# A change to a kernel

A Trainium2 kernel in raw Bass. Each change is traced through the code before it is run; then its result is given, and at the end why.

## The inputs

From the reference program:

~~~python
D_MODEL = 1024
BATCH = 1
SEQ = 256
DEPTH = 2
DEC_BATCH = 1
DEC_SEQ = 64
PAST_LEN = 256
CHUNK = 64
D_MIX = D_MODEL
CONV_DIM = D_MIX // 2
CONV_W = 3
GLA_HEADS = 4
GLA_DV = D_MIX - CONV_DIM
GLA_HEAD_V = GLA_DV // GLA_HEADS
GLA_HEAD_K = GLA_HEAD_V // 2
GLA_QK = GLA_HEADS * GLA_HEAD_K
GATE_RANK = 16
GATE_TEMP = 16.0
D_FF = 3584
N_EXPERTS = 8
TOP_K = 2
N_DENSE = (DEPTH + 1) // 2
N_MOE = DEPTH // 2
ALPHA = (2 * DEPTH) ** 0.25
BETA = (8 * DEPTH) ** -0.25
LN_EPS = 1e-5
IN_COLS = 3 * CONV_DIM + 2 * GLA_QK + 2 * GLA_DV + GATE_RANK
IN_SPLITS = (CONV_DIM, 2 * CONV_DIM, 3 * CONV_DIM, 3 * CONV_DIM + GLA_QK, 3 * CONV_DIM + 2 * GLA_QK,
             3 * CONV_DIM + 2 * GLA_QK + GLA_DV, 3 * CONV_DIM + 2 * GLA_QK + 2 * GLA_DV)
kernel_name = "hymba_conv_gla_deepnorm_stream_step"
_drawn_inputs = setup_inputs
def setup_inputs(seed: int = 0) -> dict:
    key = jax.random.key(seed)
    ks = jax.random.split(key, 24)
    f32 = jnp.float32
    def nrm(k, shape, scale):
        return jax.random.normal(k, shape, f32) * scale
    return {
        "x_prompt": nrm(ks[0], (BATCH, SEQ, D_MODEL), 1.0),
        "x_sample": nrm(ks[1], (DEC_BATCH, DEC_SEQ, D_MODEL), 1.0),
        "cache_conv": nrm(ks[2], (DEPTH, DEC_BATCH, CONV_W - 1, CONV_DIM), 1.0),
        "state_gla": nrm(ks[3], (DEPTH, DEC_BATCH, GLA_HEADS, GLA_HEAD_K, GLA_HEAD_V), 0.5),
        "ln_mix_g": 1.0 + nrm(ks[4], (DEPTH, D_MODEL), 0.02),
        "ln_mix_b": nrm(ks[5], (DEPTH, D_MODEL), 0.02),
        "w_in": nrm(ks[6], (DEPTH, D_MODEL, IN_COLS), D_MODEL ** -0.5),
        "w_alpha2": nrm(ks[7], (DEPTH, GATE_RANK, GLA_QK), GATE_RANK ** -0.5),
        "b_alpha": nrm(ks[8], (DEPTH, GLA_QK), 0.1),
        "conv_w": nrm(ks[9], (DEPTH, CONV_W, CONV_DIM), CONV_W ** -0.5),
        "gla_norm_g": 1.0 + nrm(ks[10], (DEPTH, GLA_HEAD_V), 0.02),
        "w_out": nrm(ks[11], (DEPTH, D_MIX, D_MODEL), BETA * D_MIX ** -0.5),
        "ln_ffn_g": 1.0 + nrm(ks[12], (DEPTH, D_MODEL), 0.02),
        "ln_ffn_b": nrm(ks[13], (DEPTH, D_MODEL), 0.02),
        "ffn_w_gate": nrm(ks[14], (N_DENSE, D_MODEL, D_FF), D_MODEL ** -0.5),
        "ffn_w_up": nrm(ks[15], (N_DENSE, D_MODEL, D_FF), D_MODEL ** -0.5),
        "ffn_w_down": nrm(ks[16], (N_DENSE, D_FF, D_MODEL), BETA * D_FF ** -0.5),
        "moe_router": nrm(ks[17], (N_MOE, D_MODEL, N_EXPERTS), D_MODEL ** -0.5),
        "moe_w_gate": nrm(ks[18], (N_MOE, N_EXPERTS, D_MODEL, D_FF), D_MODEL ** -0.5),
        "moe_w_up": nrm(ks[19], (N_MOE, N_EXPERTS, D_MODEL, D_FF), D_MODEL ** -0.5),
        "moe_w_down": nrm(ks[20], (N_MOE, N_EXPERTS, D_FF, D_MODEL), BETA * D_FF ** -0.5),
    }
def setup_inputs(seed=0):
    import zlib
    import numpy as np
    out = dict(_drawn_inputs(seed))
    spreads = {}
    factors = {'gla_norm_g': 6.596}
    for name, (base, spread) in spreads.items():
        noise = np.random.default_rng([zlib.crc32(name.encode()), seed]).standard_normal(out[name].shape)
        drawn = base * np.exp(spread * noise) if base else spread * noise
        out[name] = jnp.asarray(drawn.astype(out[name].dtype))
    for name, factor in factors.items():
        out[name] = (out[name] * factor).astype(out[name].dtype)
    return out
~~~

## The kernel

This version passes the check below. Parts that the changes do not touch are left out, as marked.

~~~python
from contextlib import ExitStack
import concourse.bass as bass
from concourse import mybir
F32 = mybir.dt.float32
F32R = mybir.dt.float32r
I32 = mybir.dt.int32
ALU = mybir.AluOpType
ACT = mybir.ActivationFunctionType
AXX = mybir.AxisListType.X
P = 128
UNIT = 2048
RAW = 6
# ... lines 13 to 16 left out
def hybrid_stream_step(nc, x_prompt, x_sample, cache_conv, state_gla, ln_mix_g, ln_mix_b, w_in, w_alpha2,
# ... lines 18 to 20 left out
    DEPTH, D, IN_COLS = w_in.shape
    SEQ, DEC = x_prompt.shape[1], x_sample.shape[1]
    T = SEQ + DEC
    _, _, HEADS, DK, DV = state_gla.shape
    CONV_W, CONV = conv_w.shape[1:]
    RANK = w_alpha2.shape[1]
    F = ffn_w_gate.shape[2]
    E = moe_router.shape[2]
    ALPHA = (2 * DEPTH) ** 0.25
    GATE_TEMP = 16.0
    CHUNK = 64
    KT = D // P
    TT = -(-T // P)
    TOK = [min(P, T - P * t) for t in range(TT)]
    NCH = T // CHUNK
    LAST = SEQ // CHUNK
    PAIRS = HEADS * DK // P
    VT = HEADS * DV // P
    CT = CONV // P
    FC = F // 512
# ... lines 41 to 49 left out
    TQ, TK, TV, TG = 0, 2, 4, 8
# ... lines 51 to 53 left out
    U_OUT = [12, 70]
# ... lines 55 to 83 left out
    PAIR, FINAL = pair_steps(False), pair_steps(True)
# ... lines 85 to 91 left out
    with ctx:
        def sb(name, shape, dt=F32):
            return ctx.enter_context(nc.sbuf_tensor(name, shape, dt))
        def sem(name):
            return ctx.enter_context(nc.semaphore(name))
        raw = sb("raw", [P, RAW * UNIT])
        whi = sb("whi", [P, SPLIT * UNIT], F32R)
        wlo = sb("wlo", [P, SPLIT * UNIT], F32R)
# ... lines 100 to 106 stand in the diff
        lower_e = sb("lower_e", [P, E, E])
        keep = sb("keep", [P, T])
        causal = sb("causal", [P, P], I32)
        cst = sb("cst", [P, 2])
        N_PRM = 4 * DEPTH * KT + DEPTH * PAIRS + DEPTH * CONV_W * CT + DEPTH + DEPTH * (CONV_W - 1) * CT
        prm = sb("prm", [P, N_PRM])
        LRC = 2 * RANK
# ... lines 114 to 120 stand in the diff
        sq_sum = u_mem[:, 3 * T:4 * T]
        more_no = sb("more_no", [P, ROOM, SRC])
        exp_no = sb("exp_no", [P, SRC])
        item_no = sb("item_no", [P, SLOTS])
        rstd = sb("rstd", [P, T])
# ... lines 126 to 138 left out
        proj = sbm("proj", [P, 24, T])
# ... lines 140 to 181 left out
        xt_hi = sbx(rows_a, "xt_hi", [P, TT, D], F32R)
        xt_lo = sbx(rows_a, "xt_lo", [P, TT, D], F32R)
# ... lines 184 to 187 left out
        acc_hi = sbl("acc_hi", [P, TT, D], F32R)
        acc_lo = sbl("acc_lo", [P, TT, D], F32R)
        acc_s = ExitStack()
        acc = sbx(acc_s, "acc", [P, TT, D])
# ... lines 192 to 203 left out
        pick = sbl("pick", [P, TT, 2, P], F32R)
        gT_hi = sbl("gT_hi", [P, TT * P], F32R)
        gT_lo = sbl("gT_lo", [P, TT * P], F32R)
        ident_r = sbl("ident_r", [P, P], F32R)
# ... lines 208 to 241 left out
        ys_sum = sbl("ys_sum", [P, 1])
# ... lines 243 to 249 left out
        ps = [ctx.enter_context(nc.psum_tensor(f"ps{b}", [P, 512], F32)) for b in range(8)]
        raw_landed = [sem(f"raw_landed{r}") for r in range(RAW)]
        hi_ready, lo_ready, unit_used = sem("hi_ready"), sem("lo_ready"), sem("unit_used")
        prm_landed, small_landed, state_landed, half_landed = (sem(n) for n in (
            "prm_landed", "small_landed", "state_landed", "half_landed"))
        x_landed = [sem(f"x_landed{t}") for t in range(TT)]
        const_step, const_ready = sem("const_step"), sem("const_ready")
        lr_split = sem("lr_split")
        prm_turned, prm_ready, x_turned = sem("prm_turned"), sem("prm_ready"), sem("x_turned")
        x_ready, xh_ready, xl_ready = sem("x_ready"), sem("xh_ready"), sem("xl_ready")
        tile_done = sem("tile_done")
        summed, sq_summed, squared, mean_done, msq_done, mean_sq, var_step, ln_var, rstd_ready, centered, scaled = (
            sem(n) for n in ("summed", "sq_summed", "squared", "mean_done", "msq_done", "mean_sq", "var_step", "ln_var",
                             "rstd_ready", "centered", "scaled"))
        by_layer = lambda name: [sem(f"{name}{l}") for l in range(DEPTH)]
# ... lines 265 to 269 left out
            "ds_done", "st_step", "o_done", "o_read", "o_sq", "ms_done", "ms_act", "og_step"))
        silu_done, cv_step, y_conv, rows_ready, rows_turned, rowsT_ready, yh_ready, yl_ready, r_ready = (
# ... lines 272 to 278 stand in the diff
        pick_ready, xg_hi_ready, gb_landed = sem("pick_ready"), sem("xg_hi_ready"), sem("gb_landed")
        job_done, job_read, m_silu, m_hid, hT_hi_ready = (sem(n) for n in (
            "job_done", "job_read", "m_silu", "m_hid", "hT_hi_ready"))
        ys_ready, ys_done, ys_hi_ready, ys_lo_ready = (sem(n) for n in (
            "ys_ready", "ys_done", "ys_hi_ready", "ys_lo_ready"))
        y_parked, last_parked, rows_known, acc_ready, combined, acc_hi_ready, acc_lo_ready = (sem(n) for n in (
            "y_parked", "last_parked", "rows_known", "acc_ready", "combined", "acc_hi_ready",
            "acc_lo_ready"))
        y_fetched = [[sem(f"y_fetched{m}_{t}") for t in range(TT)] for m in range(2)]
        gT_hi_ready = sem("gT_hi_ready")
        r_tok, sum_ready, mean_tok, mean_ready, sq_tok, ln_tok, rs_ready, z_ready = (sem(n) for n in (
            "r_tok", "sum_ready", "mean_tok", "mean_ready", "sq_tok", "ln_tok", "rs_ready", "z_ready"))
        y_ready, y_stored, stored = sem("y_ready"), sem("y_stored"), sem("stored")
# ... lines 292 to 300 left out
        LAYER_STORES = 2 + 2 * PAIRS
        GD_Q, GD_KD = 7, 8
# ... lines 303 to 309 stand in the diff
        SMALL_LOADS = 4
        GATHERS = KT // 2
        OUT_BANKS = [(0, 1), (2, 3), (6, 7)]
# ... lines 313 to 327 left out
        def _(sp):
            def load(n, src, a, i=None, per=0):
                if n >= RAW:
                    sp.wait_ge(lo_ready, upto(2 * (n - RAW + 1), i, 2 * per))
                sp.dma_start(slot(raw, n, RAW, a), src).then_inc(raw_landed[n % RAW], 16)
# ... lines 333 to 341 left out
            def parameters():
                row = 0
                for v, rows_of in ((ln_mix_g, "l (k p) -> (l k) p"), (ln_mix_b, "l (k p) -> (l k) p"),
# ... lines 345 to 347 left out
                    src = v if v is gla_norm_g else v.rearrange(rows_of, p=P)
                    sp.dma_start(prow[row:row + src.shape[0], :], src).then_inc(prm_landed, 16)
                    row += src.shape[0]
                sp.dma_start(w_lr[:], w_in[:, :, AL:AL + RANK].rearrange("l (k p) r -> p l k r", p=P)
                              ).then_inc(small_landed, 16)
# ... lines 353 to 359 stand in the diff
                        sp.dma_start(given[:, l, h, :], state_gla[l, 0, 2 * h:2 * h + 2].rearrange(
                            "a k v -> (a k) v")).then_inc(state_landed, 16)
            for t in range(TT):
                src = x_prompt[0, P * t:P * t + P, :] if t < TT - 1 else x_sample[0]
                sp.dma_start(x_in[0:TOK[t], t, :], src).then_inc(x_landed[t], 16)
            for h, landed in enumerate((half_landed, raw_landed[0])):
                k = slice(KT // 2 * h, KT // 2 * h + KT // 2)
                src = w_in[0, P * k.start:P * k.stop, IN_UNITS[0]:IN_UNITS[0] + 256]
                sp.dma_start(slot(raw, 0, RAW, KT)[:, k, :], src.rearrange("(k p) c -> p k c", p=P)).then_inc(landed, 16)
# ... lines 369 to 393 left out
            sp.wait_ge(xt_done, 2 * TT)
            for a, v in enumerate((ln_ffn_g, ln_ffn_b)):
                sp.dma_start(gb_rows[:, a, :], v[DEPTH - 1:DEPTH, :].to_broadcast([P, D])).then_inc(gb_landed, 16)
            sp.wait_ge(ctl_ready, 1)
# ... lines 398 to 404 left out
            for t in range(TT):
                for half in range(2):
                    cols = slice(D // 2 * half, D // 2 * half + D // 2)
                    sp.wait_ge(y_ready, 2 * t + half + 1)
                    dst = y_prompt[0, P * t:P * t + P, cols] if t < TT - 1 else y_sample[0, :, cols]
                    sp.dma_start(dst, y_out[0:TOK[t], t, cols]).then_inc(y_stored, 16)
            sp.wait_ge(y_stored, 16 * 2 * TT)
        @block.gpsimd
        def _(pool):
            done = 0
            def const(ins):
                nonlocal done
                done += 1
                ins.then_inc(const_step, 1)
                pool.wait_ge(const_step, done)
            const(pool.memset(ident[:], 0.0))
# ... lines 421 to 427 stand in the diff
            const(pool.memset(keep[:], 1.0))
            const(pool.memset(keep[:].rearrange("p (c t) -> p c t", t=CHUNK)[:, :, 0:1], 0.0))
            const(pool.affine_select(out=before[:], in_=ones[:], compare_op=ALU.is_gt, fill=0.0, base=0,
                                     pattern=[[1, P]], channel_multiplier=-1))
            const(pool.memset(lower_e[:], 1.0))
            const(pool.affine_select(out=lower_e[:], in_=lower_e[:], compare_op=ALU.is_gt, fill=0.0, base=0,
                                     pattern=[[1, E], [-1, E]], channel_multiplier=0))
            const(pool.iota(more_no[:], pattern=[[1, ROOM], [0, SRC]], base=0, channel_multiplier=0,
# ... lines 436 to 448 left out
            def add_bias(stage, o_b, scale):
                for k in range(KT):
                    pool.wait_ge(xl_ready, KT * (stage + 1) + k + 1)
                    at = o_b + KT * (stage // 2) + k
                    pool.tensor_scalar(x[:, k, :], x[:, k, :], prm[:, at:at + 1], scale, ALU.add, ALU.mult
                                       ).then_inc(x_ready, 1)
            def store(dst, src):
                pool.dma_start(dst, src).then_inc(stored, 16)
            for l in range(DEPTH):
# ... lines 458 to 465 left out
                if l == 0:
                    add_bias(0, o_mix_b, ALPHA)
                    fill = STATIC * P
# ... lines 469 to 474 stand in the diff
            def park(i, a, parked):
                pool.wait_ge(ys_ready, upto(2 * a + 3, i, 4))
                row = pool.snap(i * (2 * P) + a * P)
                pool.dma_start(y_park[bass.ds(row, P), :], ys[:]).then_inc(parked, 16)
            def fetch(m, y):
                for t in range(TT):
                    n = TOK[t]
# ... lines 482 to 497 left out
        def _(pe):
# ... lines 499 to 504 left out
            def two_tiles(n, wait_input, order=range(KT), hi=None, lo=None):
                for j, k in enumerate(order):
                    wait_input(j)
                    for half in range(2):
                        cols = slice(P * half, P * half + P)
# ... lines 510 to 518 left out
            def by_tile(n, a, half, hi=x_hi, lo=x_lo):
                cols = slice(P * half, P * half + P)
                return [(slot(whi, n, SPLIT, a)[:, k, cols], slot(wlo, n, SPLIT, a)[:, k, cols],
                         hi(k), lo(k)) for k in range(KT)]
            def keep_busy(n, bank=ps[7]):
                for _ in range(n):
                    pe.matmul(bank[:, 0:P], mean_d[:], mean_d[:], start=True, stop=True)
# ... lines 526 to 538 left out
            for k in range(X_EARLY, KT):
                pe.wait_ge(x_ready, k - X_EARLY + 1)
# ... lines 541 to 544 left out
            def first_input(j):
# ... lines 546 to 548 left out
                if j == X_EARLY:
                    pe.wait_ge(prm_landed, 16 * 8)
                    pe.wait_ge(const_ready, 1)
                    pe.wait_ge(x_ready, X_EARLY)
# ... lines 553 to 561 stand in the diff
                pe.matmul(ps[4][:, 0:T], mean_d[:], x[:, KT - 1, :], start=False, stop=True).then_inc(mean_done, 1)
                pe.wait_ge(squared, KT * (stage + 1))
                pe.matmul(ps[5][:, 0:T], mean_d[:], sq[:, (KT - 1) % 3, :], start=True, stop=False)
                pe.wait_ge(sq_summed, (KT - 1) * (stage + 1))
                pe.matmul(ps[5][:, 0:T], mean_d[:], sq_sum, start=False, stop=True).then_inc(msq_done, 1)
                keep_busy(BUSY["norm"], idle)
            def mixer(l):
# ... lines 569 to 573 left out
                def turn_kv():
# ... lines 575 to 582 left out
                    pe.wait_ge(proj_ready[l], TV + VT)
# ... lines 584 to 623 left out
                def outputs():
# ... lines 625 to 630 left out
                    for c in range(1, NCH):
                        cols = slice(CHUNK * c, CHUNK * c + CHUNK)
                        for h in range(HEADS):
                            r = slice(DK * (h % 2), DK * (h % 2) + DK)
                            s = given[r, l, h // 2, :] if c == LAST else state[r, h // 2, c, :]
                            mm = pe.matmul(ps[4 + h][:, cols], s, proj[r, TQ + h // 2, cols],
                                           start=False, stop=c == NCH - 1)
                            if c == NCH - 1:
                                mm.then_inc(o_done[l], 1)
# ... lines 640 to 652 stand in the diff
                    at = (l * KT + k) * LRC
                    pe.matmul(ps[4][:, 0:T], w_split[:, at:at + P], xh[:, k, :], start=k == 0, stop=False)
                    mm = pe.matmul(ps[4][:, 0:T], w_split[:, at:at + P], xl[:, k, :], start=False, stop=k == KT - 1)
# ... lines 656 to 658 left out
                for u in range(1, 12):
                    n = U_IN[l] + u
                    pe.wait_ge(lo_ready, 2 * (n + 1))
                    for half in range(2):
# ... lines 663 to 665 left out
                        mm.then_inc(unit_used, 2) if half else mm.then_inc(tile_done, 1)
                    if u in hooks:
                        hooks[u]()
                for u in range(UNITS_OUT):
# ... lines 670 to 674 left out
                    for half in range(2):
# ... lines 676 to 679 left out
                        mm.then_inc(unit_used, 2) if half else mm.then_inc(tile_done, 1)
                pe.wait_ge(rows_ready[l], 1)
                pe.transpose(ps[6][0:2 * (CONV_W - 1) * CT, 0:P], rows[:, :, :, :].rearrange("p a b c -> p (a b c)"),
                             ident[:]).then_inc(rows_turned[l], 1)
                norm(2 * l, lambda: pe.wait_ge(r_ready[l], KT))
            def dense_mixer():
                def chunk(c, last=False):
                    for j in range(4):
# ... lines 688 to 693 left out
                        for half in range(2):
                            bank = 2 * (j % 2) + half
                            if q == 0:
                                pe.wait_ge(d_added, upto(4 + bank + 1, c, 8))
# ... lines 698 to 700 left out
                            mm.then_inc(unit_used, 2) if half else mm.then_inc(tile_done, 1)
                    n = U_FFN + 4
                    pe.wait_ge(lo_ready, upto(2 * (n + 1), c, 2 * PER_CHUNK))
                    pe.wait_ge(d_added, upto(4, c, 8))
# ... lines 705 to 713 left out
                    mm.then_inc(unit_used, 2)
                    n = U_FFN + 5
                    pe.wait_ge(lo_ready, upto(2 * (n + 1), c, 2 * PER_CHUNK))
                    for m in range(4):
# ... lines 718 to 721 left out
                        mm.then_inc(unit_used, 2) if m == 3 else mm.then_inc(tile_done, 1)
                with pe.Fori(0, FC - 1) as c:
# ... lines 724 to 740 stand in the diff
                mm.then_inc(lg_turned, 1)
                keep_busy(BUSY["logits"], ps[0])
# ... lines 743 to 745 left out
                for t in range(1, TT):
                    pe.matmul(ps[1][:, E * t:E * TT], ones[:], sel_by(0, TT - t), start=False, stop=t == TT - 1)
                for t in range(TT):
# ... lines 749 to 754 stand in the diff
                    if g < 2:
                        pe.wait_ge(acc_ready, g + 1)
                    if g >= 2:
                        pe.wait_ge(job_read, g - 1)
                    gather(g, ps[6 + g % 2])
            def gather(g, bank):
                for kk in range(2):
# ... lines 762 to 769 stand in the diff
                unit, job = 0, GATHERS
                for part, c, half in steps:
                    a, fc = c // FC, c % FC
                    if first and (part, c, half) == ("gate", 1, 0):
                        pe.wait_ge(acc_ready, 2 * TT)
                    if part in ("gate", "up"):
                        n = U_MOE + unit
                        unit += 1
# ... lines 778 to 781 left out
                        bank = ps[2 * (c % 2) + (part == "up")]
                        for j in range(4):
# ... lines 784 to 791 left out
                            if j % 2:
                                mm.then_inc(unit_used, 1)
# ... lines 794 to 800 left out
                    elif part == "down":
# ... lines 802 to 807 left out
                        for j in range(2):
# ... lines 809 to 817 left out
                            mm.then_inc(unit_used, 1)
                    else:
                        bank = ps[6 + job % 2]
# ... lines 821 to 828 left out
                        elif part == "GT":
                            pe.wait_ge(rows_known, 2)
                            for t in range(TT):
                                mm = pe.transpose(bank[:, P * t:P * t + TOK[t]], pick_g[0:TOK[t], t, :],
                                                  ident[0:TOK[t], 0:TOK[t]])
                            mm.then_inc(job_done, 1)
                        else:
                            if c == 0:
                                pe.wait_ge(pick_ready, upto(2, i, 1))
                            gather(c, bank)
# ... lines 839 to 849 stand in the diff
                    if d:
                        kept(2)
                    for k in range(4):
                        for hT, ws in ((hT_hi, (whi, wlo)), (hT_lo, (whi,))):
                            for w in ws:
                                mm = pe.matmul(ps[4 + d][:], hT[:, (PC - 1) % 2, k, :],
                                               slot(w, n + k // 2, SPLIT, 2)[:, k % 2, cols],
                                               start=False, stop=k == 3 and hT is hT_lo)
# ... lines 858 to 864 stand in the diff
                pe.wait_ge(ys_lo_ready, 1)
                for t in range(TT):
# ... lines 867 to 875 stand in the diff
                    newest(1, t)
            turned = {}
# ... lines 878 to 881 left out
            pair(0, PAIR, first=True)
# ... lines 883 to 890 left out
        def _(act):
            def round_unit(n, i=None, per=0):
                act.wait_ge(raw_landed[n % RAW], upto(16 * (n // RAW + 1), i, 16 * (per // RAW)))
                if n < U_MOE:
                    if n >= SPLIT:
                        act.wait_ge(unit_used, upto(2 * (n - SPLIT + 1), i, 2 * per))
                    act.activation(flat(whi, n, SPLIT), flat(raw, n, RAW), ACT.Copy).then_inc(hi_ready, 2)
                    return
                for h in range(2):
                    act.wait_ge(unit_used, upto(2 * (n - SPLIT) + h + 1, i, 2 * per))
                    act.activation(part(whi, n, SPLIT, h), part(raw, n, RAW, h), ACT.Copy).then_inc(hi_ready, 1)
# ... lines 902 to 928 left out
            def norm(stage, o_b, split):
# ... lines 930 to 938 left out
                if split:
                    for k in range(KT):
                        act.wait_ge(scaled, KT * stage + k + 1)
                        act.activation(xh[:, k, :], x[:, k, :], ACT.Identity,
                                       bias=per_column(o_b, KT * (stage // 2) + k)).then_inc(xh_ready, 1)
# ... lines 944 to 950 left out
            def mixer(l):
# ... lines 952 to 954 left out
                def z():
                    for h in range(PAIRS):
                        act.wait_ge(z_done[l], h + 1)
                        act.activation(ga[:, h, :], ps[5 + h][:, 0:T], ACT.Identity,
                                       bias=per_column(o_ba, PAIRS * l + h)).then_inc(gate_act[l], 1)
                def softplus():
                    act.wait_ge(gate_dve[l], 1)
                    act.activation(gc, gc, ACT.Exp, scale=-1.0).then_inc(gate_act[l], 1)
                    act.wait_ge(gate_act[l], 3)
                    act.activation(gc, gc, ACT.Ln, bias=cst[:, 1:2]).then_inc(gate_act[l], 1)
                def exps():
                    act.wait_ge(gate_dve[l], 4)
                    act.activation(ga[:], gb, ACT.Exp, scale=1.0 / GATE_TEMP).then_inc(gate_act[l], 1)
                    act.activation(gc, gb, ACT.Exp, scale=-1.0 / GATE_TEMP).then_inc(gate_act[l], 1)
                def exp_rest():
                    act.wait_ge(gate_dve[l], 7)
                    act.activation(gc, gc, ACT.Exp, scale=1.0 / GATE_TEMP).then_inc(gate_act[l], 1)
                def read_v():
                    for t in range(2):
                        act.wait_ge(v_turned[l], t + 1)
                        act.activation(v_tok[:, t, :], ps[6 + t][:], ACT.Copy).then_inc(v_read[l], 1)
                def read_v_sample():
                    act.wait_ge(v_turned[l], 3)
                    act.activation(v_tok[0:DEC, TT - 1, :], ps[6][0:DEC, :], ACT.Copy).then_inc(v_read[l], 1)
                def silu():
                    act.wait_ge(proj_ready[l], TG + VT)
                    act.activation(proj[:, TG:TG + VT, :], proj[:, TG:TG + VT, :], ACT.Silu).then_inc(silu_done[l], 1)
                def squares():
                    act.preload_act_table_set(LOG_EXP)
                    act.wait_ge(o_done[l], HEADS)
                    for h in range(HEADS):
                        act.wait_ge(o_read[l], h + 1)
                        act.activation(proj[:, h, :], og[:, h, :], ACT.Square).then_inc(o_sq[l], 1)
# ... lines 988 to 994 stand in the diff
                        act.activation(proj[:, TV + h, :], proj[:, TV + h, :], ACT.Exp, scale=-0.5
                                       ).then_inc(ms_act[l], 1)
                def round_y(order):
                    def run():
                        for k in order:
# ... lines 1000 to 1003 left out
                            act.activation(y_hi(k), og_tile(k), ACT.Copy).then_inc(yh_ready[l], 1)
# ... lines 1005 to 1008 left out
                for u in range(12):
# ... lines 1010 to 1012 left out
                    for half in range(2):
                        if half:
                            act.wait_ge(unit_used, 2 * (n + 1))
# ... lines 1016 to 1033 left out
            def dense_mixer():
                def chunk(c, last=False):
# ... lines 1036 to 1061 left out
            def router():
                def kept(n):
# ... lines 1064 to 1066 left out
                    act.activation(acc[0:TOK[t], t, 512 * half:512 * half + 512], ps[XT_BANK[j]][0:TOK[t], :], ACT.Copy,
                                   scale=ALPHA).then_inc(acc_ready, 1)
# ... lines 1069 to 1083 left out
                act.activation(ident_r[:], ident[:], ACT.Copy).then_inc(ys_ready, 1)
# ... lines 1085 to 1087 left out
            def pair(i, steps, first=False):
                last = steps is FINAL
                unit, job = 0, GATHERS
                for part, c, half in steps:
                    if part in ("gate", "up", "down"):
                        n = U_MOE + unit
                        unit += 1
                        if not (first and unit == 1) and (not last or unit + AHEAD <= PER_PAIR):
                            round_unit(n + AHEAD, i, PER_PAIR)
                        if part == "gate" and half:
                            act.wait_ge(unit_used, upto(2 * (n + 1), i, 2 * PER_PAIR))
                            act.wait_ge(m_hid, upto(max(0, c - 1) + 1, i, PC))
                            act.activation(sg[:, c % 2, :], ps[2 * (c % 2)][:], ACT.Silu).then_inc(m_silu, 1)
                            if last and c == PC - 1:
                                act.preload_act_table_set(LOG_EXP)
# ... lines 1103 to 1109 stand in the diff
                                for d in range(2):
                                    act.wait_ge(ys_done, d + 1)
                                    act.activation(ys_hi[:, 512 * d:512 * d + 512], ps[4 + d][:], ACT.Copy,
                                                   accum_out=ys_sums[:, d:d + 1]).then_inc(ys_hi_ready, 1)
                                continue
                            act.wait_ge(unit_used, upto(2 * (n + 1), i, 2 * PER_PAIR))
# ... lines 1116 to 1120 left out
                    bank = ps[6 + job % 2]
# ... lines 1122 to 1126 left out
                    elif part == "GT":
                        act.activation(gT_hi[:, 0:T], bank[:, 0:T], ACT.Copy).then_inc(gT_hi_ready, 1)
                    else:
                        hi_of_pair(c, bank)
            def final_norm():
                act.wait_ge(mean_ready, 1)
                for t in range(TT):
                    n = TOK[t]
                    for d in range(2):
                        act.wait_ge(r_tok, TT * d + t + 1)
                        act.activation(hm[0:n, d, :], ps[OUT_BANKS[t][d]][0:n, :], ACT.Square,
                                       bias=neg_mean[0:n, t:t + 1], accum_out=sq_sums[0:n, t, d:d + 1]).then_inc(sq_tok, 1)
                    act.wait_ge(sq_tok, 3 * t + 2)
                    act.activation(eps_1[0:n, t:t + 1], sq_sums[0:n, t, 1:2], ACT.Identity, bias=cst[0:n, 0:1],
                                   scale=1.0 / D).then_inc(sq_tok, 1)
                    act.wait_ge(sq_tok, 3 * t + 3)
                    act.activation(rs_tok[0:n, t:t + 1], sq_sums[0:n, t, 0:1], ACT.Ln, bias=eps_1[0:n, t:t + 1],
                                   scale=1.0 / D).then_inc(ln_tok, 1)
# ... lines 1145 to 1160 left out
        def _(dve):
# ... lines 1162 to 1216 left out
            def norm(stage, o_g, o_b, split):
# ... lines 1218 to 1246 left out
            def mixer(l):
# ... lines 1248 to 1288 left out
                def state_chain():
# ... lines 1290 to 1302 left out
                    for c in range(1, LAST):
                        dve.wait_ge(st_step[l], done)
                        for h in range(PAIRS):
                            at = (c // 2) * 256 + DV * h
                            last = CHUNK * c + CHUNK - 1
# ... lines 1308 to 1400 left out
                for u in range(UNITS_OUT):
                    n = U_OUT[l] + u
                    rest_unit(n + AHEAD)
                    for half in range(2):
                        m = 2 * u + half
                        if half:
                            dve.wait_ge(unit_used, 2 * (n + 1))
                        else:
                            dve.wait_ge(tile_done, TD_OUT[l] + u + 1)
                        dve.scalar_tensor_tensor(out=x[:, m, :], in0=x[:, m, :], scalar=ALPHA, in1=ps[m % 4][:, 0:T],
                                                 op0=ALU.mult, op1=ALU.add).then_inc(r_ready[l], 1)
                        dve.wait_ge(r_ready[l], m + 1)
                        add_to_sums(2 * l, m)
                        if m:
                            add_to_squares(2 * l, m - 1)
                dve.wait_ge(r_ready[l], KT)
                norm(2 * l, o_mix_g, o_mix_b, l == 0)
            def dense_mixer():
                def chunk(c, last=False):
                    for j in range(PER_CHUNK):
# ... lines 1421 to 1423 left out
                        if j in (1, 3):
                            dve.wait_ge(d_hl, upto(2 * q, c, 4))
                            for half in range(2):
                                dve.wait_ge(d_silu, upto(2 * q + half + 1, c, 4))
                                if half:
                                    dve.wait_ge(unit_used, upto(2 * (n + 1), c, 2 * PER_CHUNK))
# ... lines 1430 to 1433 left out
                            for half in range(2):
                                dve.wait_ge(d_hh, upto(2 * q + half + 1, c, 4))
                                dve.tensor_tensor(hl[:, 2 * q + half, :], hid[:, half, :],
                                                  hh[:, 2 * q + half, :].bitcast(F32), ALU.subtract).then_inc(d_hl, 1)
                        elif j >= 4:
                            for m in range(4):
                                if m == 3 or j == 4 and not last:
                                    dve.wait_ge(unit_used, upto(2 * (n + 1), c, 2 * PER_CHUNK))
                                else:
                                    dve.wait_ge(tile_done, upto(TD_FFN + 4 + m + 1 + (3 if last and j == 5 else 0), c, TD_CHUNK))
# ... lines 1444 to 1459 left out
            def router():
                n = 0
                def xt_rest(first, end):
                    for m in range(first, end):
# ... lines 1464 to 1466 left out
                        cols = slice(512 * half, 512 * half + 512)
# ... lines 1468 to 1633 left out
            def pair(i, steps, step, first=False):
                last = steps is FINAL
                unit, job, turns = 0, GATHERS, 0
                for part, c, half in steps:
                    if part in ("gate", "up", "down"):
# ... lines 1639 to 1642 left out
                        if part == "up" and half:
                            dve.wait_ge(unit_used, upto(2 * (n + 1), i, 2 * PER_PAIR))
# ... lines 1645 to 1650 left out
                            if not last and c == 9:
                                make_pick(i + 1 if isinstance(i, int) else dve.snap(i + 1))
                            if last:
                                if 3 <= c < 3 + TT:
                                    combine(0, y_1, c - 3)
                                elif 9 <= c < 9 + TT:
                                    combine(1, y_2, c - 9)
# ... lines 1658 to 1665 stand in the diff
                    job += 1
                    if part == "T":
                        turns += 1
                        dve.wait_ge(hT_hi_ready, upto(turns, i, PC))
                        dve.tensor_tensor(hT_lo[:, c % 2, :, :].rearrange("p f s -> p (f s)"), bank[:],
                                          hT_hi[:, c % 2, :, :].rearrange("p f s -> p (f s)").bitcast(F32), ALU.subtract
# ... lines 1672 to 1679 left out
            def final_norm():
# ... lines 1681 to 1687 left out
                dve.tensor_reduce(ys_sum[:], ys_sums[:], AXX, ALU.add).then_inc(sum_ready, 1)
# ... lines 1689 to 1750 left out
~~~

## The check

Each version is built for the chip and then run in the instruction-level simulator with its race detector on. The run must end, and the outputs must be finite and agree with the reference within bounds. A version can fail by a data race, a semaphore race, a deadlock, NaN or inf, wrong values, a read of memory that it has not written, or a refusal by the build. The simulator fills memory that was never written with NaN and refuses most reads of bytes that still belong to an earlier tile. The race detector takes semaphore waits and drains, with what follows from them, as order. Queue order serves between TensorE's matmuls and transposes, except in the row-tile case below; on another engine it does not order a compute instruction's write after an earlier compute instruction's read, whatever the distance. It also counts as data races, when nothing orders them, two engines on one PSUM bank and 32-partition quadrant, reads included; two matmuls from different row tiles of one tiling mode into one bank and quadrant; and two Pool instructions in which different Q7 cores both read or both write the same 16 partitions, the cores being counted from each operand's start partition. A wait on an engine's compute instruction covers its earlier compute instructions. Most reads of SBUF or PSUM bytes last written under another tensor's name are refused, padding included.

## Change 1, to the kernel above

~~~diff
--- before.py
+++ after.py
@@ -100,7 +100,6 @@
         x = sb("x", [P, KT, T])
         ident = sb("ident", [P, P])
         mean_d = sb("mean_d", [P, P])
-        mean_v = sb("mean_v", [P, P])
         ones = sb("ones", [P, P])
         before = sb("before", [P, P])
         slot_no = sb("slot_no", [P, P])
@@ -114,7 +113,8 @@
         w_split = sb("w_split", [P, DEPTH * KT * LRC + P - LRC], F32R)
         w_parts = w_split[:, 0:DEPTH * KT * LRC].rearrange("p (l k c) -> p l k c", l=DEPTH, k=KT)
         w_a2 = sb("w_a2", [LRC, DEPTH, HEADS * DK])
-        w_rt = sb("w_rt", [P, KT, E])
+        w_wide = sb("w_wide", [P, KT * E + P - E])
+        w_rt = w_wide[:, 0:KT * E].rearrange("p (k e) -> p k e", e=E)
         u_mem = sb("u_mem", [P, CT * (T + 2 * (CONV_W - 1))])
         u_ext = u_mem[:, :].rearrange("p (t c) -> p t c", t=CT)
         sq = u_mem[:, 0:3 * T].rearrange("p (t c) -> p t c", t=3)
@@ -272,7 +272,7 @@
             by_layer(n) for n in ("silu_done", "cv_step", "y_conv", "rows_ready", "rows_turned", "rowsT_ready",
                                   "yh_ready", "yl_ready", "r_ready"))
         d_silu, d_hid, d_hh, d_hl, d_added = (sem(n) for n in ("d_silu", "d_hid", "d_hh", "d_hl", "d_added"))
-        lg_turned = sem("lg_turned")
+        lg_turned, cleared = sem("lg_turned"), sem("cleared")
         lg_done, xt_done, xth_ready, xtl_ready, rt_step, rt_exp, pos_done, ctl_ready = (sem(n) for n in (
             "lg_done", "xt_done", "xth_ready", "xtl_ready", "rt_step", "rt_exp", "pos_done",
             "ctl_ready"))
@@ -303,7 +303,7 @@
         TD_IN, TD_OUT = [0, 68], [12, 80]
         TD_FFN, TD_CHUNK = 16, 7
         UNITS_OUT = 4
-        BUSY = {"x lands": 5, "x tile": 2, "first unit": 5, "norm": 19, "last chunk": 8, "logits": 9, "first gather": 5}
+        BUSY = {"x lands": 5, "x tile": 2, "first unit": 5, "norm": 19, "logits": 9, "first gather": 5}
         RT_LOGITS, RT_SEL, RT_DIFF = 2, 11, 23
         XT_ORDER = [0, 2, 4, 1, 3, 5]
         XT_BANK = {0: 6, 2: 7, 4: 3, 1: 4, 3: 5, 5: 2}
@@ -353,7 +353,7 @@
                 for part in range(2):
                     sp.dma_start(w_a2[RANK * part:RANK * part + RANK, :, :], w_alpha2.rearrange("l r c -> r l c")
                                  ).then_inc(small_landed, 16)
-                sp.dma_start(w_rt[:], moe_router[0].rearrange("(k p) e -> p k e", p=P)).then_inc(small_landed, 16)
+                sp.dma_start(w_rt, moe_router[0].rearrange("(k p) e -> p k e", p=P)).then_inc(small_landed, 16)
             def given_states():
                 for l in range(DEPTH):
                     for h in range(PAIRS):
@@ -421,7 +421,7 @@
             const(pool.affine_select(out=ident[:], in_=ident[:], compare_op=ALU.not_equal, fill=1.0, base=0,
                                      pattern=[[-1, P]], channel_multiplier=1))
             const(pool.memset(mean_d[:], 1.0 / D))
-            const(pool.memset(mean_v[:], 1.0 / DV))
+            const(pool.memset(w_wide[:, KT * E:], 0.0))
             const(pool.memset(ones[:], 1.0))
             const(pool.memset(cst[:, 0:1], LN_EPS))
             const(pool.memset(cst[:, 1:2], 1.0))
@@ -469,6 +469,12 @@
                     pool.dma_start(y_park[fill:SLOTS * P, :], ffn_w_down[0, 0:SLOTS * P - fill, :]
                                    ).then_inc(y_parked, 16)
                     add_bias(1, o_ffn_b, 1.0)
+            pool.wait_ge(unit_used, 2 * (U_OUT[1] + UNITS_OUT))
+            pool.memset(xt_hi[TOK[2]:P, 2, :].bitcast(F32), 0.0).then_inc(cleared, 1)
+            pool.memset(xt_lo[TOK[2]:P, 2, :].bitcast(F32), 0.0).then_inc(cleared, 1)
+            pool.memset(acc[TOK[2]:P, 2, :], 0.0).then_inc(cleared, 1)
+            pool.memset(gT_hi[:, T:TT * P].bitcast(F32), 0.0).then_inc(cleared, 1)
+            pool.memset(gT_lo[:, T:TT * P].bitcast(F32), 0.0).then_inc(cleared, 1)
             pool.wait_ge(y_parked, 16)
             pool.wait_ge(ctl_ready, 1)
             pairs = pool.value_load(ctl[0:1, N_AT:N_AT + 1], min_val=BASE, max_val=BASE + MORE // 2)
@@ -553,9 +559,6 @@
                     pe.transpose(ps[3][:, 0:N_PRM], prow[:, :], ident[0:N_PRM, 0:N_PRM]).then_inc(prm_turned, 1)
             def norm(stage, wait_last):
                 idle = ps[0 if stage == 3 else 7]
-                if stage == 1:
-                    pe.wait_ge(d_added, 8 * FC + KT // 2)
-                    keep_busy(BUSY["last chunk"], idle)
                 pe.wait_ge(summed, (KT - 1) * (stage + 1))
                 pe.matmul(ps[4][:, 0:T], mean_d[:], rstd[:], start=True, stop=False)
                 wait_last()
@@ -640,13 +643,13 @@
                 def mean_squares():
                     for h in range(HEADS):
                         pe.wait_ge(o_sq[l], h + 1)
-                        pe.matmul(ps[4 + h][:, 0:T], mean_v[:], proj[:, h, :], start=True, stop=True
+                        pe.matmul(ps[4 + h][:, 0:T], ones[:], proj[:, h, :], start=True, stop=True
                                   ).then_inc(ms_done[l], 1)
                 hooks = {1: gates, 5: turn_kv, 6: scores, 7: states, 8: outputs, 9: mean_squares}
                 pe.wait_ge(lo_ready, 2 * (U_IN[l] + 1) if l else 1)
                 two_tiles(U_IN[l], (lambda j: pe.wait_ge(xl_ready, KT * 2 * l + j + 1)) if l else first_input)
-                pe.wait_ge(x_ready, KT * (1 + 2 * l))
                 if l == 0:
+                    pe.wait_ge(x_ready, KT)
                     pe.wait_ge(small_landed, 16 * SMALL_LOADS)
                     pe.wait_ge(lr_split, 2)
                 for k in range(KT):
@@ -724,17 +727,21 @@
                     chunk(c)
                 chunk(FC - 1, last=True)
                 norm(1, lambda: pe.wait_ge(d_added, 8 * FC + KT))
+            def turn_rows(k):
+                for t in range(TT):
+                    mm = pe.transpose(ps[XT_BANK[2 * t + k // 4]][0:TOK[t], P * (k % 4):P * (k % 4) + P],
+                                      x[:, k, P * t:P * t + TOK[t]], ident[:])
+                    if k % 4 == 3:
+                        mm.then_inc(xt_done, 1)
             def router():
                 for k in range(KT):
                     pe.wait_ge(x_ready, 3 * KT + k + 1)
-                    mm = pe.matmul(ps[0][0:E, 0:T], w_rt[:, k, :], x[:, k, :], start=k == 0, stop=k == KT - 1)
-                    if k == KT - 1:
-                        mm.then_inc(lg_done, 1)
-                    for t in range(TT):
-                        mm = pe.transpose(ps[XT_BANK[2 * t + k // 4]][0:TOK[t], P * (k % 4):P * (k % 4) + P],
-                                          x[:, k, P * t:P * t + TOK[t]], ident[:])
-                        if k % 4 == 3:
-                            mm.then_inc(xt_done, 1)
+                    mm = pe.matmul(ps[0][:, 0:T], w_wide[:, E * k:E * k + P], x[:, k, :], start=k == 0, stop=k == KT - 1)
+                    if k < KT - 2:
+                        turn_rows(k)
+                mm.then_inc(lg_done, 1)
+                turn_rows(KT - 2)
+                turn_rows(KT - 1)
                 pe.wait_ge(rt_step, RT_LOGITS)
                 for t in range(TT):
                     mm = pe.transpose(ps[1][0:TOK[t], E * t:E * t + E], lgT[:, P * t:P * t + TOK[t]], ident[0:E, 0:E])
@@ -749,6 +756,7 @@
                     mm = pe.matmul(ps[1][:, E * TT:E * TT + E], ones[:], sel_by(t, t + 1), start=t == 0, stop=t == TT - 1)
                 mm.then_inc(pos_done, 1)
                 keep_busy(BUSY["first gather"], ps[0])
+                pe.wait_ge(cleared, 5)
                 pe.wait_ge(pick_ready, 1)
                 for g in range(GATHERS):
                     pe.wait_ge(xtl_ready, TT if g < 2 else 2 * TT)
@@ -762,8 +770,8 @@
                     k = 2 * g + kk
                     for n, xt in enumerate((xt_hi, xt_lo)):
                         for t in range(TT):
-                            mm = pe.matmul(bank[:, 2 * P * kk:2 * P * kk + 2 * P], xt[0:TOK[t], t, P * k:P * k + P],
-                                           pick[0:TOK[t], t, :, :].rearrange("p a s -> p (a s)"),
+                            mm = pe.matmul(bank[:, 2 * P * kk:2 * P * kk + 2 * P], xt[:, t, P * k:P * k + P],
+                                           pick[:, t, :, :].rearrange("p a s -> p (a s)"),
                                            start=n == 0 and t == 0, stop=n == 1 and t == TT - 1)
                 mm.then_inc(job_done, 1)
             def pair(i, steps, first=False):
@@ -839,11 +847,10 @@
             HALVES = [slice(512 * d, 512 * d + 512) for d in range(2)]
             def kept(t):
                 pe.wait_ge(acc_lo_ready, t + 1)
-                n = TOK[t]
                 for d, cols in enumerate(HALVES):
-                    out = ps[OUT_BANKS[t][d]][0:n, :]
-                    pe.matmul(out, ident_r[0:n, 0:n], acc_hi[0:n, t, cols], start=True, stop=False)
-                    pe.matmul(out, ident_r[0:n, 0:n], acc_lo[0:n, t, cols], start=False, stop=False)
+                    out = ps[OUT_BANKS[t][d]][:]
+                    pe.matmul(out, ident_r[:], acc_hi[:, t, cols], start=True, stop=False)
+                    pe.matmul(out, ident_r[:], acc_lo[:, t, cols], start=False, stop=False)
             def last_down(i, n):
                 pe.wait_ge(lo_ready, upto(2 * (n + 2), i, 2 * PER_PAIR))
                 for d, cols in enumerate(HALVES):
@@ -858,7 +865,7 @@
                     mm.then_inc(ys_done, 1)
             def combine():
                 def newest(d, t):
-                    out, tokens = ps[OUT_BANKS[t][d]][0:TOK[t], :], slice(P * t, P * t + TOK[t])
+                    out, tokens = ps[OUT_BANKS[t][d]][:], slice(P * t, P * t + P)
                     pe.matmul(out, gT_hi[:, tokens], ys_hi[:, HALVES[d]], start=False, stop=False)
                     pe.matmul(out, gT_lo[:, tokens], ys_hi[:, HALVES[d]], start=False, stop=False)
                     pe.matmul(out, gT_hi[:, tokens], ys_lo[:, HALVES[d]], start=False, stop=True).then_inc(r_tok, 1)
@@ -867,9 +874,9 @@
                     newest(0, t)
                 pe.wait_ge(sum_ready, 1)
                 for t in range(TT):
-                    tokens = slice(P * t, P * t + TOK[t])
-                    pe.matmul(ps[4][0:TOK[t], t:t + 1], gT_hi[:, tokens].bitcast(F32), ys_sum[:], start=True, stop=False)
-                    mm = pe.matmul(ps[4][0:TOK[t], t:t + 1], gT_lo[:, tokens].bitcast(F32), ys_sum[:], start=False, stop=True)
+                    tokens = slice(P * t, P * t + P)
+                    pe.matmul(ps[4][:, t:t + 1], gT_hi[:, tokens].bitcast(F32), ys_sum[:], start=True, stop=False)
+                    mm = pe.matmul(ps[4][:, t:t + 1], gT_lo[:, tokens].bitcast(F32), ys_sum[:], start=False, stop=True)
                 mm.then_inc(mean_tok, 1)
                 pe.wait_ge(ys_lo_ready, 2)
                 for t in range(TT):
@@ -988,7 +995,7 @@
                 def rms():
                     for h in range(HEADS):
                         act.wait_ge(ms_done[l], h + 1)
-                        act.activation(proj[:, TV + h, :], ps[4 + h][:, 0:T], ACT.Ln, bias=cst[:, 0:1]
+                        act.activation(proj[:, TV + h, :], ps[4 + h][:, 0:T], ACT.Ln, bias=cst[:, 0:1], scale=1.0 / DV
                                        ).then_inc(ms_act[l], 1)
                     for h in range(HEADS):
                         act.wait_ge(ms_act[l], h + 1)
@@ -1103,7 +1110,7 @@
                         if last and part == "up" and half and c >= PC - TT:
                             t = c - (PC - TT)
                             act.wait_ge(combined, TT + t + 1)
-                            act.activation(acc_hi[0:TOK[t], t, :], acc[0:TOK[t], t, :], ACT.Copy).then_inc(acc_hi_ready, 1)
+                            act.activation(acc_hi[:, t, :], acc[:, t, :], ACT.Copy).then_inc(acc_hi_ready, 1)
                         if part == "down" and half and c % FC == FC - 1:
                             a = c // FC
                             if last and a:
@@ -1658,8 +1665,7 @@
                             if last and c >= PC - TT:
                                 t = c - (PC - TT)
                                 dve.wait_ge(acc_hi_ready, t + 1)
-                                dve.tensor_tensor(acc_lo[0:TOK[t], t, :], acc[0:TOK[t], t, :],
-                                                  acc_hi[0:TOK[t], t, :].bitcast(F32), ALU.subtract
+                                dve.tensor_tensor(acc_lo[:, t, :], acc[:, t, :], acc_hi[:, t, :].bitcast(F32), ALU.subtract
                                                   ).then_inc(acc_lo_ready, 1)
                         continue
                     bank = ps[6 + job % 2]
~~~

### Trace

1. The hunks, in order.
- `mean_v` is removed.
- `w_rt` becomes a view of the new `w_wide` [128, 8·8+128−8 = 184].
- New semaphore `cleared`.
- `BUSY["last chunk"]` is dropped.
- The SP load goes into the view `w_rt`.
- Pool zeroes `w_wide[:, 64:]` in place of the `mean_v` memset.
- Pool gets five memsets after `unit_used >= 148`: rows 64..127 of tile 2 of `xt_hi`, `xt_lo`, `acc`, and columns 320..383 of `gT_hi`, `gT_lo`, each `.then_inc(cleared, 1)`.
- PE `norm`: the stage 1 wait on `d_added` and its `keep_busy` go.
- `mean_squares` uses `ones`; the `x_ready` wait stays for l == 0 only.
- PE `router`: a 128-wide stationary into `ps[0]`, with `turn_rows` for k = 6, 7 moved behind `lg_done`.
- `pe.wait_ge(cleared, 5)` before the gathers.
- `gather`, `kept`, `newest` and the mean matmuls use all 128 rows.
- ACT `rms` gains `scale=1.0 / DV`.
- The ACT `acc_hi` and DVE `acc_lo` writes go to 128 rows.

2. Numbers. T = 320, TT = 3, TOK = [128, 128, 64], KT = 8, E = 8, DV = 128. `U_OUT[1] + UNITS_OUT` = 74, so Pool waits for `unit_used` 148.

3. `w_wide`. Stationary slices `E*k:E*k+P` run 0..127 for k = 0 and 56..183 for k = 7, inside 184 columns. The DMA writes columns 0..63 and the memset 64..183, which are disjoint. The DMA is covered by `small_landed >= 64` in mixer 0. The memset is one `const` call swapped for another, so the `const_step` count is unchanged, and PE waits on `const_ready` in `first_input`. Output rows 0..7 still hold the logits; rows 8..127 are finite and unused. SBUF shrinks by 512 B and grows by 736 − 256 = 480 B per partition, a net −32 B.

4. Does the wider write into `ps[0]` meet another engine? It now covers four quadrants of bank 0. At stage 3 `idle = ps[0]`, and `keep_busy` already writes `bank[:, 0:P]` on all partitions just before, so earlier readers are behind PE waits. `XT_BANK` uses banks 2..7 only, so the reader of the logits shares no bank with the delayed transposes. `xt_done` still counts 3 at k = 3 and 3 at k = 7, total 6 = 2·TT, in the same order.

5. RMS. `ones` gives the sum, and Ln takes sum/128 + eps, equal to the former mean + eps; 1/128 is a power of two, so the values agree.

6. Removed wait in `norm` stage 1. It guarded only `keep_busy` into `ps[7]`. The next write is to `ps[4]` behind `summed >= 14`. The DVE lines that raise `summed` in the dense mixer are left out.

7. Removed wait `x_ready >= 24` for l == 1. The low-rank matmuls read `xh` and `xl`; `two_tiles` has just waited `xl_ready >= 16 + j + 1` for j = 0..7, up to 24, which closes those reads. Did the wait also order Pool's `add_bias(1, ...)` writes of `x` against DVE's later read of `x[:, m, :]` in mixer 1? That read is reached through PE's `tile_done`. The Pool memsets do not help: they follow. Whether another wait on `x_ready` stands in lines 656 to 679 or 1248 to 1400 cannot be told, since they are left out. A race here is possible.

8. The Pool memsets of `xt_hi`, `xt_lo`, `acc`, `gT_*`. These tensors are allocated through `sbx` and `sbl` after the mixer tensors of `sbm`, which suggests shared bytes. `unit_used >= 148` is raised by the last output matmul of layer 1. After it PE still runs `pe.transpose(ps[6]..., rows[...])`, and Pool's own `store` DMAs of layer 1 need not have completed: no wait on `stored` precedes the memsets in the printed lines. Whether `rows` or the store sources lie under the cleared bytes depends on allocation lines that are left out.

9. Do the memsets race each other? There is no wait between the five, whereas `const` waits after each instruction. All five only write, and to different tensors. The check counts two Pool instructions in which different Q7 cores both write the same 16 partitions, cores counted from each operand's start partition.
- `xt_hi[64:128]` starts at 64: core 0 writes partitions 64..79, core 1 80..95, core 2 96..111, core 3 112..127.
- `xt_lo[64:128]` and `acc[64:128]` have the same start and the same mapping, so these three agree among themselves.
- `gT_hi[:, 320:384]` starts at 0: core 4 writes 64..79, core 5 80..95, core 6 96..111, core 7 112..127.
The memset of `acc` (core 0 on 64..79) and the next one, of `gT_hi` (core 4 on 64..79), therefore have different cores writing the same 16 partitions. The Trainium skill, "GPSIMD Engine Reference", states that consecutive Pool instructions are no barrier between cores: a core starts the next instruction once its own share is done. Nothing stands between the third and fourth memset: the increments of `cleared` are awaited only by PE. This pair is unordered on every schedule.

10. Legality of the operands. A Pool memset of 64 partitions from partition 64 lies in SBUF and is four-byte aligned. The memsets other than that of `acc` write float32r tensors through `.bitcast(F32)`, and matmuls then read them as float32r. Whether the build demands a float32r producer for such operands, the Trainium skill does not say. A refusal is possible.

11. Semaphore `cleared`. Five increments from one engine and one wait for 5, the final value: no partial count can meet it.

12. The widened reads. `gather` reads `xt[64:128, 2]` after `cleared >= 5`, written under their own names. It also reads `pick[64:128, 2]`, which gets no memset; `make_pick` is left out, and an unwritten row there would be refused as a read of memory that has not been written, despite the zero in `xt`. ACT's read of `acc[64:128, 2]` waits on `combined`, and DVE lies behind PE's gathers through `job_done`, so it follows `cleared`. `acc_hi` is then written in full, and `acc_lo` after `acc_hi_ready`. `gT` columns 320..383 are read in `newest` and the mean matmuls, later on PE than the `cleared` wait; ACT writes only `0:T`. In PSUM, `kept` with `start=True` writes all 128 rows of each bank before `newest` adds, and `ps[4][:, t:t+1]` opens and closes its group per column.

13. Weighing. The certain finding is step 9: the `acc` and `gT_hi` memsets put different cores on partitions 64..127 with no wait between them, which the check names a data race. The missing `x_ready` wait (step 7) and the reuse of bytes (step 8) would be races as well, met earlier or at the same place. A build refusal over the bitcast writes would come first but rests on nothing printed; an unwritten `pick` row would come later. The forecast is a data race.

Verdict before the run: it fails with a data race (chance of passing: 17 in 100).

### Result

The version failed with a data race.

~~~text
RaceCondition: Single-core race (core 0)
READ(x) without proper synchronization with prior op WRITE(x) which is Pool instruction #42, but this READ is only synchronized with Pool instructions through #40.
Prior Instruction I-1760 :  PL TensorScalarPtr wait:S[xl_ready]>=17 out=[dt.float32@x_set:[[2560, 128], [1, 320]]] in=[dt.float32@x_set:[[2560, 128], [1, 320]], dt.float32@prm_set+48:[[110, 128], [1, 1]], 1] op0=AluOpType.add reverse0=False op1=AluOpType.mult reverse1=False apply_transpose=False is_tensor_scalar_addr=False is_scalar_tensor_tensor=False is_tensor_tensor_scan=False negate_second_output=False  update:S[x_ready]++1
Current Instruction I-15271 : DVE TensorScalarPtr wait:S[tile_done]>=81 out=[dt.float32@x_set:[[2560, 128], [1, 320]]] in=[dt.float32@x_set:[[2560, 128], [1, 320]], 1.4142135623730951, dt.float32@ps0_set:[[512, 128], [1, 320]]] op0=AluOpType.mult reverse0=False op1=AluOpType.add reverse1=False apply_transpose=False is_tensor_scalar_addr=False is_scalar_tensor_tensor=True is_tensor_tensor_scan=False negate_second_output=False  update:S[r_ready1]++1
~~~

## Trying a fix

Step 7: Pool's `add_bias(1, ...)` write (`xl_ready` 17) and DVE's `tile_done` 81 read of `x` lack PE's removed `x_ready` wait for 24, which the repair restores. It also separates step 9's `acc` and `gT_hi` memsets, a second race.

~~~diff
--- before.py
+++ after.py
@@ -474,4 +474,5 @@
             pool.memset(xt_lo[TOK[2]:P, 2, :].bitcast(F32), 0.0).then_inc(cleared, 1)
             pool.memset(acc[TOK[2]:P, 2, :], 0.0).then_inc(cleared, 1)
+            pool.wait_ge(cleared, 3)
             pool.memset(gT_hi[:, T:TT * P].bitcast(F32), 0.0).then_inc(cleared, 1)
             pool.memset(gT_lo[:, T:TT * P].bitcast(F32), 0.0).then_inc(cleared, 1)
@@ -649,6 +650,6 @@
                 pe.wait_ge(lo_ready, 2 * (U_IN[l] + 1) if l else 1)
                 two_tiles(U_IN[l], (lambda j: pe.wait_ge(xl_ready, KT * 2 * l + j + 1)) if l else first_input)
+                pe.wait_ge(x_ready, KT * (1 + 2 * l))
                 if l == 0:
-                    pe.wait_ge(x_ready, KT)
                     pe.wait_ge(small_landed, 16 * SMALL_LOADS)
                     pe.wait_ge(lr_split, 2)
~~~

PE again passes 24 on `x_ready` before the matmuls that raise `tile_done` to 81, so DVE follows all eight stage 1 bias writes, and so do Pool's memsets through `unit_used`. The wait for 3 on `cleared` follows three increments already issued, so it cannot deadlock. The risks left are the bytes cleared at `unit_used` 148, which earlier tensors or stores may still use, and rows 64..127 of `pick`. Passing is somewhat more likely than not. Chance of passing: 66 in 100.

The patched version passed the check.

The run confirms the two edits together; the patched version was not run on a chip. The restored wait cures the reported race: DVE's reads of `x` again follow all eight bias writes. It gives up part of the change, the chance for PE's layer 1 low-rank matmuls to start before Pool has finished. A DVE wait on `x_ready` before its read of `x` might mend the reported race as well. Whether it would also put Pool's memsets behind Pool's bias writes through `unit_used` rests on left-out lines. The wait for 3 on `cleared` was not tested alone.

## Why change 1 failed

The rule comes from the check: a DVE read of bytes that Pool wrote needs a chain of semaphore waits from that write. Before the change PE's wait on `x_ready`, which preceded the increments of `tile_done` and `unit_used` that PE makes in layer 1 after `two_tiles`, was a link in that chain, although PE itself reads `xh` and `xl` there and not `x`.

The Trainium skill, "Trainium Architecture — The Big Picture", says engines synchronize only through semaphores, so on a chip only timing keeps a late Pool write from dropping the bias or corrupting the residual (not run).

The trace in hindsight. The outcome, a data race, was forecast rightly, but from another pair. Step 13 ranked step 9's `acc`/`gT_hi` memsets first. The reported race is step 7's, left there as "possible" because of left-out lines; it is met earlier.

Step 4 is false in its reason: the norm that PE runs just before `router` is `norm(2 * l, ...)` with l = 1, stage 2, where `idle` is `ps[7]`, so its `keep_busy` does not write `ps[0]`. The conclusion held all the same: the patched version keeps the wider write into `ps[0]`.

Step 9's pair was never reported by a run: the first failure came before it, and the patched version waits on `cleared` between those two memsets. The build accepted the bitcast memsets (step 10). The patched version keeps the code doubted in steps 6, 8 and 12, and the check found no race, NaN or stale read there.

To carry over. When a wait is removed, even from an engine that does not itself read the awaited bytes, list the other engines that read or write those bytes behind that engine's later increments, and check that each still has a chain of waits to the writer. Rank such a race by where it falls in the run, ahead of later ones.
